# A change to a kernel

A Trainium2 kernel in raw Bass. Each change is traced through the code before it is run; then its result is given, and at the end why.

## The inputs

From the reference program:

~~~python
D_MODEL = 1024
BATCH = 1
SEQ = 256
DEPTH = 2
GRID_W = 64
CTX_LEN = 256
LN_EPS = 1e-5
D_CONV = 512
CONV_WIDTH = 31
N_Q_HEADS = 8
N_KV_HEADS = 2
HEAD_DIM = 64
WINDOW = 128
BLOCK = 128
ROPE_BASE = 10000.0
D_ATTN = N_Q_HEADS * HEAD_DIM
D_KV = N_KV_HEADS * HEAD_DIM
N_MLSTM_HEADS = 4
MLSTM_HEAD_DIM = 128
D_MLSTM = N_MLSTM_HEADS * MLSTM_HEAD_DIM
CHUNK = 64
N_GATE_COLS = 2 * 2 * N_MLSTM_HEADS
N_BRANCHES = 3
IN_SPLITS = (2 * D_CONV, D_ATTN, D_KV, D_KV, D_MLSTM, D_MLSTM, D_MLSTM, D_MLSTM, N_GATE_COLS, N_BRANCHES * D_MODEL)
D_IN = 2 * D_CONV + D_ATTN + 2 * D_KV + 4 * D_MLSTM + N_GATE_COLS + N_BRANCHES * D_MODEL
N_EXPERTS = 16
N_GROUPS = 4
EXPERTS_PER_GROUP = N_EXPERTS // N_GROUPS
TOP_K = 2
D_EXPERT = 512
kernel_name = "hybrid_conv_swa_mlstm_moe_dit"
_drawn_inputs = setup_inputs
def setup_inputs(seed: int = 0) -> dict:
    key = jax.random.key(seed)
    ks = iter(jax.random.split(key, 40))
    f32 = jnp.float32
    def nrm(shape, scale):
        return jax.random.normal(next(ks), shape, f32) * scale
    D = D_MODEL
    beta = (8.0 * DEPTH) ** -0.25
    f_bias = jnp.linspace(3.0, 6.0, N_MLSTM_HEADS, dtype=f32)
    ig_b = nrm((DEPTH, 2, N_MLSTM_HEADS), 0.1)
    fg_b = f_bias + nrm((DEPTH, 2, N_MLSTM_HEADS), 0.1)
    return {
        "x": nrm((BATCH, SEQ, D), 1.0),
        "c": nrm((BATCH, D), 1.0),
        "ctx": nrm((BATCH, CTX_LEN, D), 1.0),
        "c_ctx": nrm((D,), 1.0),
        "ln_in_g": 1.0 + nrm((D,), 0.02),
        "ln_in_b": nrm((D,), 0.02),
        "w_router": nrm((D, N_EXPERTS), D ** -0.5),
        "b_router": nrm((N_EXPERTS,), 0.01),
        "w_mod": nrm((DEPTH, D, 6 * D), D ** -0.5),
        "b_mod": nrm((DEPTH, 6 * D), 0.02),
        "w_in": nrm((DEPTH, D, D_IN), D ** -0.5),
        "conv_w": nrm((DEPTH, CONV_WIDTH, D_CONV), CONV_WIDTH ** -0.5),
        "conv_b": nrm((DEPTH, D_CONV), 0.02),
        "conv_ln_g": 1.0 + nrm((DEPTH, D_CONV), 0.02),
        "conv_ln_b": nrm((DEPTH, D_CONV), 0.02),
        "w_a_out": nrm((DEPTH, D_CONV, D), D_CONV ** -0.5),
        "attn_sink": nrm((DEPTH, N_Q_HEADS), 0.5),
        "w_b_out": nrm((DEPTH, D_ATTN, D), D_ATTN ** -0.5),
        "mlstm_gate_b": jnp.stack([ig_b, fg_b], axis=2),
        "mlstm_norm_g": 1.0 + nrm((DEPTH, D_MLSTM), 0.02),
        "w_c_out": nrm((DEPTH, D_MLSTM, D), D_MLSTM ** -0.5),
        "w_out": nrm((DEPTH, D, D), beta * D ** -0.5),
        "ln1_g": 1.0 + nrm((DEPTH, D), 0.02),
        "ln1_b": nrm((DEPTH, D), 0.02),
        "moe_w_gu": nrm((DEPTH, N_EXPERTS, D, 2 * D_EXPERT), D ** -0.5),
        "moe_w_dn": nrm((DEPTH, N_EXPERTS, D_EXPERT, D), beta * D_EXPERT ** -0.5),
        "ln2_g": 1.0 + nrm((DEPTH, D), 0.02),
        "ln2_b": nrm((DEPTH, D), 0.02),
    }
def setup_inputs(seed=0):
    import zlib
    import numpy as np
    out = dict(_drawn_inputs(seed))
    spreads = {}
    factors = {'conv_b': 6.042,
     'conv_ln_g': 7.382,
     'conv_ln_b': 8.0,
     'attn_sink': 22.82,
     'mlstm_norm_g': 7.351}
    for name, (base, spread) in spreads.items():
        noise = np.random.default_rng([zlib.crc32(name.encode()), seed]).standard_normal(out[name].shape)
        drawn = base * np.exp(spread * noise) if base else spread * noise
        out[name] = __import__('jax').numpy.asarray(drawn.astype(out[name].dtype))
    for name, factor in factors.items():
        out[name] = (out[name] * factor).astype(out[name].dtype)
    return out
~~~

## The kernel

This version passes the check below. Parts that the changes do not touch are left out, as marked.

~~~python
from contextlib import ExitStack
import numpy as np
import concourse.bass as bass
from concourse import mybir
F32 = mybir.dt.float32
ALU = mybir.AluOpType
ACT = mybir.ActivationFunctionType
AX_X = mybir.AxisListType.X
P = 128
D = 1024
KD = D // P
DEPTH = 2
S_LAT, S_CTX = 256, 256
T = S_LAT + S_CTX
TT = T // P
D_CONV, TAPS = 512, 31
PAD = TAPS // 2
CT = D_CONV // P
NQ, NKV, DH = 8, 2, 64
NH, MH = 4, 128
WINDOW, GRID_W, ROPE_BASE = 128, 64, 10000.0
NE, NG, EPG, DE, TOP_K = 16, 4, 4, 512, 2
# ... lines 23 to 28 left out
NS = 6
# ... lines 30 to 34 left out
SH1, SC1, G1, SH2, SC2, G2 = 0, 8, 16, 24, 32, 40
N_MOD = 6 * KD
UNITS = [(h, d) for h in range(NH) for d in range(2)]
def token_tiles(layer):
    return TT if layer < DEPTH - 1 else S_LAT // P
def attention_units(layer):
# ... lines 41 to 46 stand in the diff
        full = [(P, 2 * P)] if d == 0 else []
    elif s == 1:
# ... lines 49 to 63 left out
    return out
def blocks(layer):
# ... lines 66 to 75 stand in the diff
        order += [("v", l), ("ig", l)]
        order += [("qk", l, t) for t in (4, 5, 0, 1, 2, 3)]
# ... lines 78 to 99 stand in the diff
        order += [("g2", l, c) for c in range(4)]
        order += [("count", l)]
# ... lines 102 to 111 left out
    partner = np.arange(P) + np.where(second, -nf, nf)
    perm = np.zeros((P, P), np.float32)
    perm[partner, np.arange(P)] = 1.0
# ... lines 115 to 128 left out
def build(nc, a, out):
    order, place = psum_order()
    with ExitStack() as ctx:
        def sb(name, shape):
            return ctx.enter_context(nc.sbuf_tensor(name, shape, F32))
# ... lines 134 to 136 left out
        arena = sb("arena", [P, KD, T])
        upad = sb("upad", [P, CT, 2, S_LAT + 2 * PAD])
        convT = sb("convT", [P, CT, T])
        qkT = sb("qkT", [P, 6, T])
        v_tok = sb("v_tok", [P, TT, NKV * DH])
# ... lines 142 to 144 left out
        yab = sb("yab", [P, 8, T])
        wgate = sb("wgate", [P, KD, P])
        wrouter = sb("wrouter", [P, KD, NE])
        ident = sb("ident", [P, P])
        perm = sb("perm", [P, P])
        before = sb("before", [P, P])
        block_row = sb("block_row", [1, 32])
        rope = sb("rope", [P, 2, S_LAT])
# ... lines 153 to 160 stand in the diff
        modT = sb("modT", [P, DEPTH, N_MOD, 2])
        gate_bias = sb("gate_bias", [P, DEPTH])
# ... lines 163 to 166 left out
        gate_cols = sb("gate_cols", [P, 8, 64])
# ... lines 168 to 171 left out
        mv = sb("mv", [P, TT, 2])
        sd = sb("sd", [P, TT])
# ... lines 174 to 179 stand in the diff
        r_sel = sb("r_sel", [P, TT, NE])
# ... lines 181 to 197 left out
        n_blocks = [blocks(l) for l in range(DEPTH)]
# ... lines 199 to 204 stand in the diff
        s_buf = arena
        w_buf = arena
# ... lines 207 to 225 left out
        def sem(name):
            return ctx.enter_context(nc.semaphore(name))
        ready = [sem(f"psum_ready{b}") for b in range(BANKS)]
        drained = [sem(f"psum_drained{b}") for b in range(BANKS)]
        loaded = [sem(f"slot_loaded{s}") for s in range(NS)]
        k_copy_loaded = sem("k_copy_loaded")
        setup_loaded = sem("setup_loaded")
        x_loaded = sem("x_loaded")
        ln_loaded = sem("ln_rows_loaded")
        wgate_loaded = sem("wgate_loaded")
# ... lines 236 to 247 stand in the diff
        hc_ready, hsq_ready, hvar, hstd, hn_ready = (sem("head_centered"), sem("head_squares"), sem("head_var"),
                                                     sem("head_std"), sem("head_normed"))
        merged_ready = sem("merged_ready")
        ROLE = {"x0": 0, "x1": 1, "g": 2, "h": 3, "u": 4, "d0": 5, "d1": 6}
        blk_ready = {r: sem(f"block_{r}_ready") for r in ROLE}
        blk_drained = {r: sem(f"block_{r}_drained") for r in ROLE}
# ... lines 254 to 259 left out
        dve_chain, act_chain, out_sent = sem("dve_chain"), sem("act_chain"), sem("out_sent")
        def bank(*key):
            return psum[place[key][0]]
        def wait_ready(eng, *key):
            eng.wait_ge(ready[place[key][0]], place[key][1] + 1)
        def wait_bank(pe, *key):
            if place[key][1] > 0:
                pe.wait_ge(drained[place[key][0]], place[key][1])
        def wait_drained(eng, *key):
            eng.wait_ge(drained[place[key][0]], place[key][1] + 1)
        def ready_of(*key):
            return ready[place[key][0]]
        def drained_of(*key):
            return drained[place[key][0]]
# ... lines 274 to 284 left out
        def slot8(s):
            return ring[:, s, :].rearrange("p (k n) -> p k n", k=KD)
        def slot4(s):
            return ring[:, s, :].rearrange("p (k n) -> p k n", k=FT)
        stream = []
        for l in range(DEPTH):
# ... lines 291 to 299 stand in the diff
            used(("kk", l), ("qk", l, 5))
            for c in range(2):
                used(("q", l, c), ("qk", l, 2 * c + 1))
            for c in range(4):
                used(("mqk", l, c), ("mqk", l, 2 * c + 1))
            for c in range(2):
# ... lines 306 to 311 stand in the diff
                used(("bgb", l, j), ("bgb", l, last))
                used(("bgc", l, j), ("bgc", l, last))
# ... lines 314 to 325 left out
        index = {key: n for n, (key, _, _) in enumerate(stream)}
        def slot_of(*key):
            return index[key] % NS
        def wait_slot(eng, *key):
            eng.wait_ge(loaded[index[key] % NS], 32 * (index[key] // NS + 1))
        block = ctx.enter_context(nc.Block())
        @block.sync
        def _(sp):
            def load(key, offset=None):
                s = index[key] % NS
# ... lines 336 to 342 stand in the diff
                    j = key[2]
                    pairs = [(w8[:, :, g * P:(g + 1) * P],
                              win[l][:, :, C_A + g * D_CONV + j * P:C_A + g * D_CONV + (j + 1) * P]) for g in range(2)]
                elif kind == "v":
                    pairs = [(w8[:, 4 * g:4 * g + 4, 0:P], win[l][:, 4 * g:4 * g + 4, C_V:C_V + P]) for g in range(2)]
                elif kind == "kk":
                    copies = [(w8[:, :, (2 * g + r) * DH:(2 * g + r + 1) * DH],
                               win[l][:, :, C_K + g * DH:C_K + (g + 1) * DH]) for r in range(2) for g in range(NKV)]
                    pairs = copies[0:2]
                    for dst, src in copies[2:4]:
                        sp.dma_start(dst, src).then_inc(k_copy_loaded, 16)
                elif kind in ("q", "mqk", "mv", "mo"):
                    c0 = {"q": C_Q, "mqk": C_MQ, "mv": C_MV, "mo": C_MO}[kind] + 256 * key[2]
                    pairs = [(w8[:, 4 * g:4 * g + 4, :], win[l][:, 4 * g:4 * g + 4, c0:c0 + 256]) for g in range(2)]
                elif kind in ("bga", "bgb", "bgc"):
                    c0 = C_BG + "abc".index(kind[2]) * D + 256 * key[2]
                    pairs = [(w8[:, 4 * g:4 * g + 4, :], win[l][:, 4 * g:4 * g + 4, c0:c0 + 256]) for g in range(2)]
                elif kind == "yab":
                    c = slice(256 * key[2], 256 * key[2] + 256)
                    pairs = [(w8[:, 4 * g:4 * g + 4, :], wbr[l][g][:, :, c]) for g in range(2)]
                elif kind == "yc":
                    c = slice(256 * key[2], 256 * key[2] + 256)
                    pairs = [(w8[:, 2 * g:2 * g + 2, :], wbr[l][2][:, 2 * g:2 * g + 2, c]) for g in range(2)]
                elif kind == "out":
                    c = slice(256 * key[2], 256 * key[2] + 256)
                    pairs = [(w8[:, 4 * g:4 * g + 4, :], wout[l][:, 4 * g:4 * g + 4, c]) for g in range(2)]
                else:
                    e, x = offset, key[3]
                    half = int(x[1])
                    if x[0] == "d":
                        src = a["moe_w_dn"][l, e].rearrange("(k p) n -> p k n", p=P)[:, :, half * 512:half * 512 + 512]
                    else:
                        c = "gu".index(x[0]) * DE
                        src = a["moe_w_gu"][l, e].rearrange("(k p) n -> p k n", p=P)[:, 4 * half:4 * half + 4, c:c + DE]
                    pairs = [(w4[:, 2 * g:2 * g + 2, :], src[:, 2 * g:2 * g + 2, :]) for g in range(2)]
                for dst, src in pairs:
                    sp.dma_start(dst, src).then_inc(loaded[s], 16)
            def load_when_free(key, offset=None):
                n = index[key]
                if n >= NS:
                    sp.wait_ge(stream[n - NS][1], stream[n - NS][2])
                load(key, offset)
            def load_tokens(l, b, u):
                sp.dma_start(x_blk[:, u, :], xs[bass.ds(b * CAP, CAP), :]).then_inc(x_blk_loaded[u], 16)
            def expert(b):
                return sp.value_load(expert_id[0:1, bass.ds(b, 1)], min_val=0, max_val=NE - 1)
            keys = [key for key, _, _ in stream]
            at = 0
# ... lines 391 to 405 stand in the diff
                    e = expert(0)
                    for x in ("g0", "g1", "u0", "u1"):
                        load_when_free(("moe", l, 0, x), e)
                    sp.wait_ge(scattered, 16 * sum(2 * token_tiles(x) for x in range(l + 1)))
# ... lines 410 to 469 left out
        def _(pool):
# ... lines 471 to 510 left out
            for l in range(DEPTH):
# ... lines 512 to 515 left out
                for typ in range(2):
                    for d in range(2):
                        c = C_MG + 8 * d + 4 * typ
# ... lines 519 to 525 stand in the diff
                    for u, (b0, b1) in enumerate(((0, nb // 2), (nb // 2, nb))):
                        pool.dma_start(rows[:, b0:b1, :], zeros.unsqueeze(1).broadcast_to([P, b1 - b0, D]))\
                            .then_inc(y_stored[u], 16)
                for which, (g, b) in enumerate((("ln1_g", "ln1_b"), ("ln2_g", "ln2_b"))):
                    if which == 0:
                        wait_ready(pool, "bgc", l, KD - 1)
# ... lines 532 to 544 left out
        n_att = [0, len(attention_units(0)), len(attention_units(0)) + len(attention_units(1))]
        @block.tensor
        def _(pe):
            def mm(dst, lhsT, rhs, start=True, stop=True):
                return nc.tensor.matmul(dst, lhsT, rhs, start=start, stop=stop)
            def done(ins, *key):
                ins.then_inc(ready_of(*key), 1)
            pe.wait_ge(setup_loaded, SETUP)
            prep = bank("prep")
            n_small = N_MOD + 12
# ... lines 555 to 561 stand in the diff
                    last = nc.tensor.transpose(prep[:, o:o + TAPS], cw_rows[:, l, j * P:(j + 1) * P],
                                               ident[0:TAPS, 0:TAPS])
            done(last, "prep")
# ... lines 565 to 589 stand in the diff
                        wait_bank(pe, which and "tr2" or "tr1", l, k)
# ... lines 591 to 599 left out
                def by_channel(w, cols, width, *key):
                    wait_bank(pe, *key)
                    for k in range(KD):
                        last = mm(bank(*key)[:, 0:width], w[:, k, cols:cols + P], uT[:, k, 0:width], k == 0, k == KD - 1)
                    done(last, *key)
# ... lines 605 to 627 left out
                for t in range(6):
                    wait_drained(pe, "qk", l, t)
                    wait_bank(pe, "perm", l, t)
                    done(mm(bank("perm", l, t)[:, 0:S_LAT], perm[:, :], qkT[:, t, 0:S_LAT]), "perm", l, t)
                for c in range(4):
# ... lines 633 to 639 stand in the diff
                        for h in range(tiles // 2):
                            wait_bank(pe, kind, l, c, h)
                            for t in (2 * h, 2 * h + 1):
                                for k in range(KD):
# ... lines 644 to 665 stand in the diff
                    if i < len(units):
                        qt, h = units[i]
                        k0, k1 = key_range(qt)
# ... lines 669 to 681 left out
                    if 0 <= i - 3 < len(units):
                        m = i - 3
                        qt, h = units[m]
                        k0, k1 = key_range(qt)
                        if m == 0:
                            wait_drained(pe, "v", l)
# ... lines 688 to 698 stand in the diff
                    for h in range(TT // 2):
                        wait_drained(pe, "mv", l, c, h)
                for i in range(len(UNITS) + 2):
# ... lines 702 to 713 left out
                    if 0 <= i - 2 < len(UNITS):
# ... lines 715 to 717 left out
                        for half in range(nt // 2):
                            wait_bank(pe, "hv", l, m, half)
                            for t in (2 * half, 2 * half + 1):
                                tiles = scan_tiles(t, d)
                                for s in tiles:
                                    o = (t % 2) * (MH + 1)
                                    last = mm(bank("hv", l, m, half)[:, o:o + MH + 1],
# ... lines 725 to 730 stand in the diff
                    for t in range(nt):
# ... lines 732 to 744 stand in the diff
                    wab, wc = slot8(slot_of("yab", l, j // 2)), slot8(slot_of("yc", l, j // 2))
                    for key, w, k0, y, y0 in (("ya", wab, 0, yab, 0), ("yb", wab, 4, yab, 4), ("yc_", wc, 0, yc, 0)):
# ... lines 747 to 750 left out
                        for k in range(4):
                            last = mm(bank(key, l, j)[:, 0:n], w[:, k0 + k, cols:cols + P], y[:, y0 + k, 0:n],
# ... lines 753 to 758 stand in the diff
                        for j in range(4):
                            last = mm(bank(*key)[:, j * P:(j + 1) * P],
                                      modT[:, l, first + 4 * (c % 2) + j, c // 2:c // 2 + 1].broadcast_to([P, P]),
                                      ident[:, :])
# ... lines 763 to 772 stand in the diff
                                last = mm(bank("out", l, c, h)[:, (t % 2) * 256:(t % 2 + 1) * 256],
# ... lines 774 to 866 left out
        def _(act):
            chain = [0]
            def link(ins):
                chain[0] += 1
                ins.then_inc(act_chain, 1)
                act.wait_ge(act_chain, chain[0])
# ... lines 873 to 875 left out
            def norm_std(first, tiles):
                act.wait_ge(ln_var, first)
                f(sd[:, 0:tiles], mv[:, 0:tiles, 1], ACT.Sqrt, bias=eps[:, :]).then_inc(ln_std, 1)
            act.wait_ge(consts_set, 1)
            norm_std(1, TT)
# ... lines 881 to 887 stand in the diff
                        wait_ready(act, key, l, k)
# ... lines 889 to 894 left out
                for j in range(CT):
# ... lines 896 to 898 left out
                    f(arena[:, 4 + j % 2, 0:n], bank("gate", l, j)[:, 0:n], ACT.Sigmoid).then_inc(drained_of("gate", l, j), 1)
                wait_ready(act, "v", l)
                f(v_tok[:, :, :], bank("v", l)[:, :].rearrange("p (t d) -> p t d", t=TT), ACT.Copy)\
                    .then_inc(drained_of("v", l), 1)
                for t in (4, 5, 0, 1, 2, 3):
# ... lines 904 to 909 stand in the diff
                    f(mqk[:, t, 0:w], bank("mqk", l, t)[:, 0:w], ACT.Copy,
                      scale=1.0 if t < 4 else K_SCALE).then_inc(drained_of("mqk", l, t), 1)
                for c in range(2):
                    for h in range(TT // 2):
                        wait_ready(act, "mv", l, c, h)
                        key = ("mv", l, c, h)
# ... lines 916 to 921 stand in the diff
                        wait_ready(act, *key)
                        f(mo_tok[:, 2 * h:2 * h + 2, 2 * c:2 * c + 2, :],
                          bank(*key)[:, :].rearrange("p (t g d) -> p t g d", t=2, g=2), ACT.Sigmoid)\
# ... lines 925 to 932 stand in the diff
                for j in range(CT):
                    f(yab[:, j, 0:n], convT[:, j, 0:n], ACT.Silu, bias=smallT[:, l, N_MOD + 8 + j:N_MOD + 9 + j],
                      scale=smallT[:, l, N_MOD + 4 + j:N_MOD + 5 + j]).then_inc(ya_ready, 1)
# ... lines 936 to 941 left out
                for i in range(len(units) + 2):
# ... lines 943 to 950 left out
                    if 0 <= i - 2 < len(units):
                        m = i - 2
                        k0, k1 = key_range(units[m][0])
                        wait_ready(act, "PT", l, m)
                        if m >= 2:
# ... lines 956 to 961 stand in the diff
                    act.wait_ge(tri_ready, len(UNITS) * l + i + 1)
# ... lines 963 to 1027 left out
        def _(dve):
            v = nc.vector
            chain = [0]
            def link(ins):
                chain[0] += 1
                ins.then_inc(dve_chain, 1)
                dve.wait_ge(dve_chain, chain[0])
# ... lines 1035 to 1042 left out
            wait_ready(dve, "prep")
            prep = bank("prep")
            v.tensor_copy(smallT[:, :, :], prep[:, 0:120].rearrange("p (l c) -> p l c", l=DEPTH))
            v.tensor_copy(cT[:, :, :], prep[:, 120:136].rearrange("p (c k) -> p k c", c=2)).then_inc(c_ready, 1)
# ... lines 1047 to 1052 stand in the diff
                    link(v.bn_stats(st[:, t, 6:12], H[:, t, 512:1024]))
                    last = v.bn_aggr(mv[:, t, :], st[:, t, :])
# ... lines 1055 to 1058 left out
                for t in range(tiles):
                    link(v.tensor_scalar(H[:, t, :], H[:, t, :], mv[:, t, 0:1], rstd[:, t:t + 1], ALU.subtract, ALU.mult))
                    link(v.tensor_tensor(H[:, t, :], H[:, t, :], ln_g, ALU.mult))
                    v.tensor_tensor(H[:, t, :], H[:, t, :], ln_b, ALU.add).then_inc(h_ready, 1)
            dve.wait_ge(x_loaded, 32)
            layer_norm(0, TT)
            for l in range(DEPTH):
# ... lines 1066 to 1078 stand in the diff
                        wait_ready(dve, key, l, k)
                        for c in range(max(1, tiles // 2)):
# ... lines 1081 to 1099 left out
                for w in range(TAPS):
                    for j in range(CT):
                        src = upad[:, j, 0:streams, w:w + S_LAT]
# ... lines 1103 to 1108 left out
                    if w < TAPS - 1:
# ... lines 1110 to 1122 stand in the diff
                    .then_inc(drained_of("mean", l), 1)
                wait_drained(dve, "var", l)
                link(v.reciprocal(yab[:, 0, 0:n], yab[:, 0, 0:n]))
                v.tensor_tensor(convT[:, :, 0:n], convT[:, :, 0:n],
                                yab[:, 0:1, 0:n].broadcast_to([P, CT, n]), ALU.mult).then_inc(scaled_ready, 1)
# ... lines 1128 to 1150 left out
                link(v.tensor_tensor(grow[0:64, 3, :], grow[0:64, 3, :], grow[0:64, 0, :], ALU.add))
                link(v.tensor_scalar(grow[0:64, 0, :], grow[0:64, 0, :], -1.0, None, ALU.mult))
# ... lines 1153 to 1162 stand in the diff
                        qt, h = units[i]
                        k0, k1 = key_range(qt)
# ... lines 1165 to 1168 left out
                        if k0 == 0:
                            ins = v.scalar_tensor_tensor(s_buf[:, b, :], bank("S", l, i)[:, :], A_SCALE, band[:, qt, :],
                                                         ALU.mult, ALU.add)
                        else:
                            ins = v.tensor_scalar(s_buf[:, b, k0:k1], bank("S", l, i)[:, k0:k1], A_SCALE, None, ALU.mult)
# ... lines 1174 to 1178 left out
                    if 0 <= i - 1 < len(units):
                        m = i - 1
                        b = m % 3
# ... lines 1182 to 1197 stand in the diff
                    wait_ready(dve, "bm", l, i)
# ... lines 1199 to 1214 left out
                def outputs(i):
                    h, d = UNITS[i]
                    r = 32 * d + h
                    for half in range(nt // 2):
# ... lines 1219 to 1225 left out
                        for t in range(2):
                            dst = hacc[:, 2 * half + t, h, :]
                            src = b[:, t * (MH + 1):t * (MH + 1) + MH]
                            if d == 0:
                                last = v.tensor_scalar(dst, src, den[:, 2, t:t + 1], None, ALU.mult)
                            else:
                                last = v.scalar_tensor_tensor(dst, src, den[:, 2, t:t + 1], dst, ALU.mult, ALU.add)
# ... lines 1233 to 1246 stand in the diff
                link(v.tensor_scalar(hs[:, 0], hs[:, 0], 1.0 / MH, None, ALU.mult))
# ... lines 1248 to 1250 left out
                v.tensor_reduce(hs[:, 1], hsq[:, 0:nt], AX_X, ALU.add).then_inc(hvar, 1)
# ... lines 1252 to 1259 left out
                for j in range(KD):
                    for b, (key, gkey) in enumerate((("ya", "bga"), ("yb", "bgb"), ("yc_", "bgc"))):
# ... lines 1262 to 1264 left out
                        v.tensor_tensor(dst, bank(key, l, j)[:, 0:n], sig[:, 3 * (j % 2) + b, 0:n], ALU.mult)\
                            .then_inc(drained_of(key, l, j), 1)
# ... lines 1267 to 1269 left out
                        if b == 2:
# ... lines 1271 to 1278 stand in the diff
                        key = ("out", l, c, h)
# ... lines 1280 to 1415 left out
~~~

## The check

Each version is built for the chip and then run in the instruction-level simulator with its race detector on. The run must end, and the outputs must be finite and agree with the reference within bounds. A version can fail by a data race, a semaphore race, a deadlock, NaN or inf, wrong values, a read of memory that it has not written, or a refusal by the build. The simulator fills memory that was never written with NaN and refuses most reads of bytes that still belong to an earlier tile.

## Change 1, to the kernel above

~~~diff
--- before.py
+++ after.py
@@ -41,6 +41,11 @@
     return [(qt, h) for qt in range(token_tiles(layer)) for h in range(NQ)]
 def key_range(qt):
     return (0, T) if qt < S_LAT // P else (S_LAT, T)
+MOD_FIRST = 8
+def later_modulation(layer):
+    if layer:
+        return []
+    return [(0, n) for n in range(MOD_FIRST, N_MOD // 2)] + [(1, n) for n in range(N_MOD // 2)]
 def scan_ranges(s, d, n):
     lat, ctx = (0, 2 * P), None
     if s == 0:
@@ -66,10 +71,10 @@
     tokens = token_tiles(layer) * P
     return (TOP_K * tokens - NE) // CAP + NE
 def psum_order():
-    order = [("prep",)]
+    order = [("prep",)] + [("mod", 0, n) for n in range(MOD_FIRST)]
     for l in range(DEPTH):
         nt = token_tiles(l)
-        order += [("mod", l)]
+        later = later_modulation(l)
         order += [("tr1", l, k) for k in range(KD)]
         for j in range(CT):
             order += [("val", l, j), ("gate", l, j)]
@@ -78,22 +83,31 @@
         order += [("perm", l, t) for t in range(6)]
         order += [("mqk", l, t) for t in range(8)]
         order += [("mv", l, c, h) for c in range(2) for h in range(TT // 2)]
+        order += [("mean", l)]
         order += [("mo", l, c, h) for c in range(2) for h in range(nt // 2)]
-        order += [("mean", l), ("var", l), ("cols", l)]
+        order += [("var", l)]
         n = len(attention_units(l))
         for i in range(n + 3):
             order += [("S", l, i)] if i < n else []
             order += [("PT", l, i - 2)] if 0 <= i - 2 < n else []
             order += [("PV", l, i - 3)] if 0 <= i - 3 < n else []
+            order += [("mod",) + later[i]] if i < len(later) and i < n else []
+        order += [("yb_rows", l, t) for t in range(nt)]
+        order += [("cols", l)]
+        later = later[n:]
         n = len(UNITS)
         for i in range(n + 2):
             order += [("bm", l, i)] if i < n else []
             order += [("st", l, i - 1, s) for s in range(TT)] if 0 <= i - 1 < n else []
             order += [("hv", l, i - 2, t) for t in range(nt // 2)] if 0 <= i - 2 < n else []
+            order += [("mod",) + later[i]] if i < len(later) else []
+        order += [("bga", l, 0), ("bgb", l, 0), ("bgc", l, 0)]
         order += [("yc", l, h) for h in range(NH)]
-        order += [(b, l, j) for j in range(KD) for b in ("bga", "bgb", "bgc", "ya", "yb", "yc_")]
+        for j in range(KD):
+            order += [(b, l, j) for b in ("bga", "bgb", "bgc")] if j else []
+            order += [(b, l, j) for b in ("ya", "yb", "yc_")]
         order += [("g1", l, c) for c in range(4)]
-        order += [("out", l, c, h) for c in range(4) for h in range(nt // 2)]
+        order += [("out", l, c, h) for h in range(nt // 2) for c in range(4)]
         order += [("tr2", l, k) for k in range(KD)]
         order += [("router", l)]
         order += [("nat", l, t, h) for t in range(nt) for h in range(2)]
@@ -153,8 +167,6 @@
         band = sb("band", [P, 2, T])
         tri = sb("tri", [P, 2, P])
         ones_mean = sb("ones_mean", [P, P])
-        small_rows = sb("small_rows", [N_MOD + 12, DEPTH, P])
-        c_rows = sb("c_rows", [16, P])
         smallT = sb("smallT", [P, DEPTH, N_MOD + 12])
         cT = sb("cT", [P, KD, 2])
         cwT = sb("cwT", [P, DEPTH, CT, TAPS])
@@ -174,6 +186,7 @@
         rstd = sb("rstd", [P, TT])
         a_max = sb("a_max", [P, 3, 2])
         a_sum = sb("a_sum", [P, 3, 4])
+        a_rden = sb("a_rden", [P, 4, 1])
         den = sb("den", [P, 3, 2])
         hstat = sb("hstat", [P, 4, TT * NH])
         r_sc = sb("r_sc", [P, TT, NE])
@@ -199,6 +212,8 @@
         xs = nc.dram_tensor("xs", [(n_blocks[0] + 2) * CAP, D], F32).ap()
         ys = nc.dram_tensor("ys", [n_blocks[0] * CAP, D], F32).ap()
         cw_rows = arena[0:TAPS, 0:DEPTH, :]
+        small_rows = arena[0:N_MOD + 12, 2, 0:DEPTH * P].rearrange("r (l c) -> r l c", l=DEPTH)
+        c_rows = arena[0:16, 3, 0:P]
         flat = arena[:, :, :].rearrange("p a b -> p (a b)")
         sq = flat[:, 0:CT * T].rearrange("p (a b) -> p a b", a=CT)
         grow = arena
@@ -236,12 +251,12 @@
         wgate_cleared = sem("wgate_cleared")
         consts_set = sem("consts_set")
         c_ready = sem("c_ready")
-        mod_slot_used = sem("mod_slot_used")
         h_ready = sem("h_ready")
         ln_var, ln_std = sem("ln_var"), sem("ln_std")
         conv_ready, sq_ready, scaled_ready, ya_ready = (sem("conv_ready"), sem("conv_squares"), sem("conv_scaled"),
                                                         sem("ya_ready"))
         rope_ready = sem("rope_ready")
+        yb_done = sem("attention_done")
         gate_x, gate_l, gate_m, gate_em = sem("gate_negabs"), sem("gate_softplus"), sem("gate_m"), sem("gate_exp_m")
         s_ready, p_exp, p_ready = sem("scores_ready"), sem("probs_exp"), sem("probs_ready")
         tri_ready = sem("tri_ready")
@@ -291,9 +306,8 @@
             nt = token_tiles(l)
             def used(key, last):
                 stream.append((key, ready_of(*last), place[last][1] + 1))
-            for n in range(N_MOD // 2 - 1):
-                stream.append((("mod", l, n), mod_slot_used, l * (N_MOD // 2 - 1) + n + 1))
-            used(("mod", l, N_MOD // 2 - 1), ("mod", l))
+            for n in range(MOD_FIRST if l == 0 else 0):
+                used(("mod", l, n), ("mod", l, n))
             for j in range(CT):
                 used(("a", l, j), ("gate", l, j))
             used(("v", l), ("v", l))
@@ -306,6 +320,8 @@
                 used(("mv", l, c), ("mv", l, c, TT // 2 - 1))
             for c in range(2):
                 used(("mo", l, c), ("mo", l, c, nt // 2 - 1))
+            for x in later_modulation(l):
+                used(("mod",) + x, ("mod",) + x)
             for j in range(KD // 2):
                 last = 2 * j + 1
                 used(("bga", l, j), ("bga", l, last))
@@ -336,7 +352,7 @@
                 w8, w4 = slot8(s), slot4(s)
                 kind, l = key[0], key[1]
                 if kind == "mod":
-                    n = key[2] if offset is None else offset
+                    n = key[2]
                     src = wmod[l][:, :, bass.ds(n * 256, 256)]
                     pairs = [(w8[:, 0:4, :], src[:, 0:4, :]), (w8[:, 4:8, :], src[:, 4:8, :])]
                 elif kind == "a":
@@ -391,15 +407,7 @@
             while at < len(keys):
                 key = keys[at]
                 l = key[1]
-                if key[0] == "mod":
-                    for n in range(NS):
-                        load_when_free(("mod", l, n))
-                    with sp.Fori(1, N_MOD // 2 // NS) as i:
-                        for n in range(NS):
-                            sp.wait_ge(mod_slot_used, (i - 1) * NS + (l * (N_MOD // 2 - 1) + n + 1))
-                            load(("mod", l, n), i * NS + n)
-                    at += N_MOD // 2
-                elif key[0] == "moe":
+                if key[0] == "moe":
                     nb = n_blocks[l]
                     base = index[("moe", l, 0, "g0")]
                     sp.wait_ge(counted, l + 1)
@@ -519,7 +527,7 @@
                         r = 64 * typ + 32 * d
                         pool.dma_start(wgate[:, :, r:r + NH], win[l][:, :, c:c + NH]).then_inc(wgate_loaded, 16)
                 if l == 0:
-                    wait_ready(pool, "mod", 0)
+                    wait_ready(pool, "mod", 0, MOD_FIRST - 1)
                     pool.wait_ge(zeros_set, 1)
                     rows = xs.rearrange("(b p) d -> p b d", p=P)
                     nb = n_blocks[0] + 2
@@ -555,7 +563,7 @@
             for l in range(DEPTH):
                 nc.tensor.transpose(prep[:, l * n_small:(l + 1) * n_small], small_rows[:, l, :],
                                     ident[0:n_small, 0:n_small])
-            nc.tensor.transpose(prep[:, 120:136], c_rows[:, :], ident[0:16, 0:16])
+            nc.tensor.transpose(prep[:, 120:136], c_rows, ident[0:16, 0:16])
             for l in range(DEPTH):
                 for j in range(CT):
                     o = 136 + (l * CT + j) * TAPS
@@ -565,25 +573,20 @@
             for l in range(DEPTH):
                 nt = token_tiles(l)
                 n = nt * P
-                pe.wait_ge(c_ready, 2)
-                wait_bank(pe, "mod", l)
-                b = bank("mod", l)
-                def modulation(i, last_iteration):
-                    for j in range(NS):
-                        m = index[("mod", l, j)]
-                        pe.wait_ge(loaded[m % NS], i * 32 + 32 * (m // NS + 1))
-                        w = slot8(m % NS)
-                        for half in range(2):
-                            for k in range(KD):
-                                last = mm(b[:, bass.ds(i * (4 * NS) + (4 * j + 2 * half), 2)],
-                                          w[:, k, half * P:(half + 1) * P], cT[:, k, :], k == 0, k == KD - 1)
-                        if last_iteration and j == NS - 1:
-                            done(last, "mod", l)
-                        else:
-                            last.then_inc(mod_slot_used, 1)
-                with pe.Fori(0, N_MOD // 2 // NS - 1) as i:
-                    modulation(i, False)
-                modulation(N_MOD // 2 // NS - 1, True)
+                def modulation(m, x):
+                    wait_slot(pe, "mod", m, x)
+                    wait_bank(pe, "mod", m, x)
+                    w = slot8(slot_of("mod", m, x))
+                    for half in range(2):
+                        for k in range(KD):
+                            last = mm(bank("mod", m, x)[:, 2 * half:2 * half + 2], w[:, k, half * P:(half + 1) * P],
+                                      cT[:, k, :], k == 0, k == KD - 1)
+                    done(last, "mod", m, x)
+                if l == 0:
+                    pe.wait_ge(c_ready, 2)
+                    for x in range(MOD_FIRST):
+                        modulation(0, x)
+                later = later_modulation(l)
                 def transposes(which, tiles):
                     first = h_base[2 * l + which] - (TT if (l, which) == (0, 0) else token_tiles(l - 1 + which))
                     for k in range(KD):
@@ -633,7 +636,8 @@
                     wait_slot(pe, "mqk", l, c)
                     for g in range(2):
                         by_channel(slot8(slot_of("mqk", l, c)), g * P, n if c < 2 else T, "mqk", l, 2 * c + g)
-                for kind, tiles in (("mv", TT), ("mo", nt)):
+                for kind, tiles, norm, src, src_ready in (("mv", TT, "mean", convT, conv_ready),
+                                                          ("mo", nt, "var", sq, sq_ready)):
                     for c in range(2):
                         wait_slot(pe, kind, l, c)
                         w = slot8(slot_of(kind, l, c))
@@ -644,22 +648,11 @@
                                     last = mm(bank(kind, l, c, h)[:, (t % 2) * 256:(t % 2 + 1) * 256],
                                               uT[:, k, t * P:(t + 1) * P], w[:, k, :], k == 0, k == KD - 1)
                             done(last, kind, l, c, h)
-                pe.wait_ge(conv_ready, l + 1)
-                wait_bank(pe, "mean", l)
-                for j in range(CT):
-                    last = mm(bank("mean", l)[:, 0:n], ones_mean[:, :], convT[:, j, 0:n], j == 0, j == CT - 1)
-                done(last, "mean", l)
-                pe.wait_ge(sq_ready, l + 1)
-                wait_bank(pe, "var", l)
-                for j in range(CT):
-                    last = mm(bank("var", l)[:, 0:n], ones_mean[:, :], sq[:, j, 0:n], j == 0, j == CT - 1)
-                done(last, "var", l)
-                pe.wait_ge(gate_em, l + 1)
-                wait_bank(pe, "cols", l)
-                for i in range(8):
-                    src = grow[0:64, 5 if i < 4 else 6, (i % 4) * P:(i % 4 + 1) * P]
-                    last = nc.tensor.transpose(bank("cols", l)[:, i * 64:(i + 1) * 64], src, ident[0:64, 0:64])
-                done(last, "cols", l)
+                    pe.wait_ge(src_ready, l + 1)
+                    wait_bank(pe, norm, l)
+                    for j in range(CT):
+                        last = mm(bank(norm, l)[:, 0:n], ones_mean[:, :], src[:, j, 0:n], j == 0, j == CT - 1)
+                    done(last, norm, l)
                 units = attention_units(l)
                 pe.wait_ge(rope_ready, 6 * (l + 1))
                 for i in range(len(units) + 3):
@@ -688,11 +681,26 @@
                         wait_drained(pe, "PT", l, m)
                         wait_bank(pe, "PV", l, m)
                         g = h // 4
-                        r = DH * (h % 2)
                         for kt in range(k0 // P, k1 // P):
-                            last = mm(bank("PV", l, m)[r:r + DH, 0:P], v_tok[:, kt, g * DH:(g + 1) * DH],
-                                      s_buf[:, 3 + m % 2, kt * P:(kt + 1) * P], kt == k0 // P, kt == k1 // P - 1)
+                            last = mm(bank("PV", l, m)[:, 0:DH], s_buf[:, 3 + m % 2, kt * P:(kt + 1) * P],
+                                      v_tok[:, kt, g * DH:(g + 1) * DH], kt == k0 // P, kt == k1 // P - 1)
                         done(last, "PV", l, m)
+                    if i < min(len(later), len(units)):
+                        modulation(*later[i])
+                for t in range(nt):
+                    wait_bank(pe, "yb_rows", l, t)
+                    wait_drained(pe, "PV", l, NQ * (t + 1) - 1)
+                    for c in range(4):
+                        last = nc.tensor.transpose(bank("yb_rows", l, t)[:, c * P:(c + 1) * P],
+                                                   convT[:, t, c * P:(c + 1) * P], ident[:, :])
+                    done(last, "yb_rows", l, t)
+                later = later[len(units):]
+                pe.wait_ge(gate_em, l + 1)
+                wait_bank(pe, "cols", l)
+                for i in range(8):
+                    src = grow[0:64, 5 if i < 4 else 6, (i % 4) * P:(i % 4 + 1) * P]
+                    last = nc.tensor.transpose(bank("cols", l)[:, i * 64:(i + 1) * 64], src, ident[0:64, 0:64])
+                done(last, "cols", l)
                 for t in range(8):
                     wait_drained(pe, "mqk", l, t)
                 for c in range(2):
@@ -725,6 +733,14 @@
                                               w_buf[:, 4 * (m % 2) + s, t * P:(t + 1) * P],
                                               mv_tok[:, s, h, :], s == tiles[0], s == tiles[-1])
                             done(last, "hv", l, m, half)
+                    if i < len(later):
+                        modulation(*later[i])
+                def branch_gates(j):
+                    for b in ("bga", "bgb", "bgc"):
+                        if j % 2 == 0:
+                            wait_slot(pe, b, l, j // 2)
+                        by_channel(slot8(slot_of(b, l, j // 2)), (j % 2) * P, n, b, l, j)
+                branch_gates(0)
                 pe.wait_ge(hn_ready, l + 1)
                 for h in range(NH):
                     wait_bank(pe, "yc", l, h)
@@ -732,13 +748,12 @@
                         last = nc.tensor.transpose(bank("yc", l, h)[:, t * P:(t + 1) * P], hacc[:, t, h, :], ident[:, :])
                     done(last, "yc", l, h)
                 pe.wait_ge(ya_ready, CT * (l + 1))
-                wait_drained(pe, "PV", l, len(units) - 1)
+                for t in range(nt):
+                    wait_drained(pe, "yb_rows", l, t)
                 for j in range(KD):
                     cols = (j % 2) * P
-                    for b in ("bga", "bgb", "bgc"):
-                        if j % 2 == 0:
-                            wait_slot(pe, b, l, j // 2)
-                        by_channel(slot8(slot_of(b, l, j // 2)), cols, n, b, l, j)
+                    if j:
+                        branch_gates(j)
                     if j % 2 == 0:
                         wait_slot(pe, "yab", l, j // 2)
                         wait_slot(pe, "yc", l, j // 2)
@@ -753,6 +768,8 @@
                                       k == 0, k == 3)
                         done(last, key, l, j)
                 def gate_rows(which, first):
+                    for x in range(first // 2, first // 2 + 4):
+                        wait_drained(pe, "mod", l, x)
                     for c in range(4):
                         key = ("g1" if which == 0 else "g2", l, c)
                         wait_bank(pe, *key)
@@ -763,10 +780,11 @@
                         done(last, *key)
                 gate_rows(0, G1)
                 pe.wait_ge(merged_ready, KD * (l + 1))
-                for c in range(4):
-                    wait_slot(pe, "out", l, c)
-                    w = slot8(slot_of("out", l, c))
-                    for h in range(nt // 2):
+                for h in range(nt // 2):
+                    for c in range(4):
+                        if h == 0:
+                            wait_slot(pe, "out", l, c)
+                        w = slot8(slot_of("out", l, c))
                         wait_bank(pe, "out", l, c, h)
                         for t in (2 * h, 2 * h + 1):
                             for k in range(KD):
@@ -881,7 +899,8 @@
             for l in range(DEPTH):
                 nt = token_tiles(l)
                 n = nt * P
-                wait_drained(act, "mod", l)
+                for x in range(MOD_FIRST):
+                    wait_drained(act, "mod", l, x)
                 def modulate(which, key, tiles):
                     sh, sc = (SH1, SC1) if which == 0 else (SH2, SC2)
                     for k in range(1, KD, 2):
@@ -904,6 +923,10 @@
                     w = T if t >= 4 else n
                     wait_ready(act, "qk", l, t)
                     f(qkT[:, t, 0:w], bank("qk", l, t)[:, 0:w], ACT.Copy).then_inc(drained_of("qk", l, t), 1)
+                for t in range(6):
+                    wait_ready(act, "perm", l, t)
+                    f(arena[:, t // 2, (t % 2) * S_LAT:(t % 2 + 1) * S_LAT], bank("perm", l, t)[:, 0:S_LAT], ACT.Copy)\
+                        .then_inc(drained_of("perm", l, t), 1)
                 for t in range(8):
                     w = n if t < 4 else T
                     wait_ready(act, "mqk", l, t)
@@ -916,6 +939,8 @@
                         f(mv_tok[:, 2 * h:2 * h + 2, 2 * c:2 * c + 2, 0:MH],
                           bank(*key)[:, :].rearrange("p (t g d) -> p t g d", t=2, g=2), ACT.Copy)\
                             .then_inc(drained_of(*key), 1)
+                wait_drained(act, "mean", l)
+                f(sq[:, :, 0:n], convT[:, :, 0:n], ACT.Square).then_inc(sq_ready, 1)
                 for c in range(2):
                     for h in range(nt // 2):
                         key = ("mo", l, c, h)
@@ -925,8 +950,6 @@
                             .then_inc(drained_of(*key), 1)
                 for u in range(2):
                     act.wait_ge(y_stored[u], 16)
-                wait_drained(act, "mean", l)
-                f(sq[:, :, 0:n], convT[:, :, 0:n], ACT.Square).then_inc(sq_ready, 1)
                 wait_ready(act, "var", l)
                 f(yab[:, 0, 0:n], bank("var", l)[:, 0:n], ACT.Sqrt, bias=eps[:, :]).then_inc(drained_of("var", l), 1)
                 act.wait_ge(scaled_ready, l + 1)
@@ -956,6 +979,10 @@
                             wait_ready(act, "PV", l, m - 2)
                         f(s_buf[:, 3 + m % 2, k0:k1], bank("PT", l, m)[:, k0:k1], ACT.Copy)\
                             .then_inc(drained_of("PT", l, m), 1)
+                for t in range(nt):
+                    wait_ready(act, "yb_rows", l, t)
+                    f(yab[:, 4:8, t * P:(t + 1) * P], bank("yb_rows", l, t)[:, :].rearrange("p (c q) -> p c q", c=4),
+                      ACT.Copy).then_inc(drained_of("yb_rows", l, t), 1)
                 for i in range(len(UNITS)):
                     h, d = UNITS[i]
                     r = 32 * d + h
@@ -1047,6 +1074,9 @@
             v.tensor_copy(cwT[:, :, :, :], prep[:, 136:136 + 8 * TAPS].rearrange("p (l j w) -> p l j w", l=DEPTH, j=CT))\
                 .then_inc(drained_of("prep"), 1)
             dve.wait_ge(drained_of("prep"), 1)
+            for sc in (SC1, SC2):
+                last = v.tensor_scalar(smallT[:, :, sc:sc + KD], smallT[:, :, sc:sc + KD], 1.0, None, ALU.add)
+            link(last)
             def layer_norm(which, tiles):
                 for t in range(tiles):
                     v.bn_stats(st[:, t, 0:6], H[:, t, 0:512])
@@ -1066,13 +1096,18 @@
                 nt = token_tiles(l)
                 n = nt * P
                 streams = nt // 2
-                wait_ready(dve, "mod", l)
-                link(v.tensor_tensor(modT[:, l, :, :], bank("mod", l)[:, 0:2 * N_MOD].rearrange("p (m c) -> p m c", c=2),
-                                     smallT[:, l, 0:N_MOD].unsqueeze(2).broadcast_to([P, N_MOD, 2]), ALU.add))
-                v.tensor_scalar(modT[:, l, SC1:SC1 + 8, :], modT[:, l, SC1:SC1 + 8, :], 1.0, None, ALU.add)
-                v.tensor_scalar(modT[:, l, SC2:SC2 + 8, :], modT[:, l, SC2:SC2 + 8, :], 1.0, None, ALU.add)\
-                    .then_inc(drained_of("mod", l), 1)
-                wait_drained(dve, "mod", l)
+                def modulation(m, x):
+                    wait_ready(dve, "mod", m, x)
+                    v.tensor_tensor(modT[:, m, 2 * x:2 * x + 2, :],
+                                    bank("mod", m, x)[:, 0:4].rearrange("p (m c) -> p m c", c=2),
+                                    smallT[:, m, 2 * x:2 * x + 2].unsqueeze(2).broadcast_to([P, 2, 2]), ALU.add)\
+                        .then_inc(drained_of("mod", m, x), 1)
+                if l == 0:
+                    for x in range(MOD_FIRST):
+                        modulation(0, x)
+                later = later_modulation(l)
+                for x in range(MOD_FIRST):
+                    wait_drained(dve, "mod", l, x)
                 def modulate(which, key, tiles):
                     sh, sc = (SH1, SC1) if which == 0 else (SH2, SC2)
                     for k in range(0, KD, 2):
@@ -1110,13 +1145,12 @@
                         link(last)
                 last.then_inc(conv_ready, 1)
                 for t in range(6):
-                    wait_ready(dve, "perm", l, t)
-                    v.tensor_tensor(arena[:, 6, 0:S_LAT], bank("perm", l, t)[:, 0:S_LAT], rope[:, 1, :], ALU.mult)\
-                        .then_inc(drained_of("perm", l, t), 1)
+                    wait_drained(dve, "perm", l, t)
+                    partner = arena[:, t // 2, (t % 2) * S_LAT:(t % 2 + 1) * S_LAT]
+                    v.tensor_tensor(partner, partner, rope[:, 1, :], ALU.mult)
                     link(v.tensor_tensor(qkT[:, t, 0:S_LAT], qkT[:, t, 0:S_LAT], rope[:, 0, :], ALU.mult))
-                    v.tensor_tensor(qkT[:, t, 0:S_LAT], qkT[:, t, 0:S_LAT], arena[:, 6, 0:S_LAT], ALU.add)\
-                        .then_inc(rope_ready, 1)
-                    dve.wait_ge(rope_ready, 6 * l + t + 1)
+                    v.tensor_tensor(qkT[:, t, 0:S_LAT], qkT[:, t, 0:S_LAT], partner, ALU.add).then_inc(rope_ready, 1)
+                dve.wait_ge(rope_ready, 6 * (l + 1))
                 wait_ready(dve, "mean", l)
                 v.tensor_tensor(convT[:, :, 0:n], convT[:, :, 0:n],
                                 bank("mean", l)[:, 0:n].unsqueeze(1).broadcast_to([P, CT, n]), ALU.subtract)\
@@ -1153,10 +1187,7 @@
                 reorder(negM_tok[:, :], grow[0:64, 0, :], True)
                 reorder(grow[0:64, 5, :], grow[0:64, 2, :], True)
                 reorder(grow[0:64, 4, :], grow[0:64, 3, :], True).then_inc(gate_m, 1)
-                wait_ready(dve, "cols", l)
-                v.tensor_copy(gate_cols[:, :, :], bank("cols", l)[:, :].rearrange("p (i r) -> p i r", i=8))\
-                    .then_inc(drained_of("cols", l), 1)
-                wait_drained(dve, "cols", l)
+                dve.wait_ge(gate_m, l + 1)
                 units = attention_units(l)
                 for i in range(len(units) + 3):
                     if i < len(units):
@@ -1182,16 +1213,23 @@
                         k0, k1 = key_range(units[m][0])
                         dve.wait_ge(p_exp, n_att[l] + m + 1)
                         link(v.tensor_tensor(a_sum[:, b, 2:3], a_sum[:, b, 0:1], a_sum[:, b, 1:2], ALU.add))
-                        link(v.reciprocal(a_sum[:, b, 3:4], a_sum[:, b, 2:3]))
-                        v.tensor_scalar(s_buf[:, b, k0:k1], s_buf[:, b, k0:k1], a_sum[:, b, 3:4], None, ALU.mult)\
-                            .then_inc(p_ready, 1)
+                        v.reciprocal(a_rden[:, m % 4, :], a_sum[:, b, 2:3]).then_inc(p_ready, 1)
                     if 0 <= i - 3 < len(units):
                         m = i - 3
                         qt, h = units[m]
-                        r = slice(DH * (h % 2), DH * (h % 2) + DH)
                         wait_ready(dve, "PV", l, m)
-                        v.tensor_copy(yab[r, 4 + h // 2, qt * P:(qt + 1) * P], bank("PV", l, m)[r, 0:P])\
-                            .then_inc(drained_of("PV", l, m), 1)
+                        dve.wait_ge(p_ready, n_att[l] + m + 1)
+                        if m == 0:
+                            dve.wait_ge(ya_ready, CT * (l + 1))
+                        v.tensor_scalar(convT[:, qt, h * DH:(h + 1) * DH], bank("PV", l, m)[:, 0:DH],
+                                        a_rden[:, m % 4, :], None, ALU.mult).then_inc(drained_of("PV", l, m), 1)
+                    if i < min(len(later), len(units)):
+                        modulation(*later[i])
+                later = later[len(units):]
+                wait_ready(dve, "cols", l)
+                v.tensor_copy(gate_cols[:, :, :], bank("cols", l)[:, :].rearrange("p (i r) -> p i r", i=8))\
+                    .then_inc(drained_of("cols", l), 1)
+                wait_drained(dve, "cols", l)
                 def triangles(i):
                     h, d = UNITS[i]
                     r = 32 * d + h
@@ -1233,14 +1271,14 @@
                         last.then_inc(drained_of("hv", l, i, half), 1)
                         wait_drained(dve, "hv", l, i, half)
                 for i in range(len(UNITS) + 2):
-                    if i == 0:
-                        dve.wait_ge(ya_ready, CT * (l + 1))
                     if i < len(UNITS):
                         triangles(i)
                     if 0 <= i - 1 < len(UNITS):
                         weights(i - 1)
                     if 0 <= i - 2 < len(UNITS):
                         outputs(i - 2)
+                    if i < len(later):
+                        modulation(*later[i])
                 hs = hstat[:, :, 0:NH * nt].rearrange("p a (t h) -> p a t h", t=nt)
                 hv = hacc[:, 0:nt]
                 link(v.tensor_reduce(hs[:, 0], hv, AX_X, ALU.add))
@@ -1271,8 +1309,8 @@
                             v.tensor_tensor(merged[:, j, 0:n], merged[:, j, 0:n], sig[:, 6, 0:n], ALU.add)\
                                 .then_inc(merged_ready, 1)
                             dve.wait_ge(merged_ready, l * KD + j + 1)
-                for c in range(4):
-                    for h in range(nt // 2):
+                for h in range(nt // 2):
+                    for c in range(4):
                         if (c, h) == (0, 0):
                             for x in range(4):
                                 wait_drained(dve, "g1", l, x)
~~~

### Trace

1. Hunks in order.
- `MOD_FIRST = 8`, `later_modulation`: a list of 16+24=40 (layer, n) pairs for layer 0, empty for layer 1.
- `psum_order`: mod becomes one entry per column block; mean, var, cols, bga/bgb/bgc 0 and out are reordered; `yb_rows` is new.
- `small_rows` and `c_rows` become views of arena slots 2 and 3; `a_rden` is new.
- Semaphores: `mod_slot_used` goes, `yb_done` comes.
- Stream and SP: mod loads are static; the Fori is gone.
- Pool waits for mod 7.
- PE: modulation, mean/var placement, PV orientation, `yb_rows`, late cols, `branch_gates(0)` before yc, out with h outer.
- ACT: perm drains into arena 0..2, Square earlier, `yb_rows` drain.
- DVE: +1 folded into `smallT`, rope from `partner`, `a_rden` scaling into `convT`, cols drain after attention, modulation in both loops, out order.

2. Does PE issue match `psum_order`? Start: prep, mod 0..7, tr1. Middle: mv, mean, mo, var, as the `kind, norm` loop issues them. Attention: S, PT, PV, then `("mod",)+later[i]` when `i < n`; PE has `if i < min(len(later), len(units))` last. Layer 0 has 32 units, so 32 mods go here and 8 remain. Then yb_rows, cols. The mLSTM loop has 10 trips and takes the 8 at i=0..7, after hv in both places. bga/bgb/bgc 0, yc and the rest agree; out is h outer on both PE and DVE. The orders match.

3. Weight slots. The layer 0 stream before moe is 8+16+40+20+4=88 entries, formerly 24+40=64; 88%6=4 and 64%6=4. Layer 1 had 64 and now has 40, so its moe base is 128 plus the moe entries both times. Slot phase is unchanged. Later mods stand after mo and before bga in the stream, as PE consumes them. With h outer, the four out slots are live together; four fit in `NS = 6`. The slot is freed by the last h (that line is left out), which is issued after the earlier h on PE.

4. Arena views at start. small_rows is partitions 0..59 of slot 2, columns 0..255; c_rows is slot 3; cw_rows is slots 0..1. They are disjoint. PE reads all of them after `SETUP`. The first printed overwrite of slots 0..2 is the ACT perm copy, after `wait_ready(act, "perm", ...)`, which is later on PE than prep. Ordered.

5. Modulation values. `bank[:, 2*half:2*half+2]` gives four columns, (m c) with c=2, added to `smallT[:, m, 2x:2x+2]`. Scale columns 8..15 and 32..39 received +1.0 once, after `dve.wait_ge(drained_of("prep"), 1)`, with `link(last)`. Half 1 opens with start after half 0 has closed; the Trainium skill's PSUM page says start clears bits, not data, so half 0 survives. tr1 needs channels 0..15, that is x=0..7, and both ACT and DVE wait for those. G1=16 needs x 8..11 and G2 needs 20..23, waited in `gate_rows`. SH2/SC2 (x 12..19) are written by DVE in layer 0's attention and mLSTM loops; tr2 needs `h_ready`, which DVE raises much later. Closed.

6. Rope. ACT writes `arena[:, t//2, ...]` for t=0..5, six disjoint halves. DVE waits drained, multiplies in place, links the next multiply, then adds. PE's read of qkT precedes perm ready. Could Square clobber `partner`? sq is slots 0..3, but Square follows mean drained, which DVE raises after `dve.wait_ge(rope_ready, 6 * (l + 1))`. Closed.

7. mean/var. PE waits `conv_ready`, issues mean, then mo, then waits `sq_ready`. ACT does the mv drains, mean drained, Square, then mo drains. DVE reaches mean after conv and rope; perm drains precede mv on ACT. No cycle. The `y_stored` wait now follows Square. Does zeros lie in arena 0..3? Its definition is left out. The wait still stands before the `yab[:, 0, ...]` write, so this stays a small risk.

8. Gates against attention. cols is now read after attention: grow rows 5 and 6. `s_buf` uses slots 0..4, so those rows survive. DVE overwrites slots 0..2 having waited only `gate_m`. ACT's exp to row 6 reads, by the printed `reorder(grow[0:64, 4, :], ...)`, row 4 as far as can be told; ACT itself writes slots 3 and 4 only after `wait_ready(act, "PT", l, m)`, which follows, through PE and DVE, ACT's own later `p_exp` increment. The exp line is left out. w_buf reaches slots 5 and 6 in the mLSTM loop, after DVE's `wait_drained(dve, "cols", l)`, and ACT waits `tri_ready`. Closed on printed lines.

9. PV. lhsT is P^T [k, 128 q], rhs is v [k, 64], output [128 q, 64]: legal and correct. Scaling comes after. `a_rden[m % 4]`: m=0 is written at i=1, read at i=3; at i=3 m=2 is written to slot 2; slot 0 is rewritten at i=5. The wait `p_ready >= n_att+m+1` covers the scalar read. PT starts on p_ready, and the reciprocal follows DVE's `p_exp` wait, so exp has landed.

10. convT reuse. PV writes `convT[:, qt, h*64..]` only after `ya_ready`, the last Silu read. For t=0, PE waits for PV 7; for t=3, PV 31. The transpose of c-block c gives channels 128c.., placed at `yab[:, 4+c]`, equal to the former h//2 layout. Each fits a 2 KiB bank. The removed `i == 0` ya_ready wait: if hacc shares convT, its first write follows hv ready, later on PE than yb_rows; the Silu reads are covered by m==0. Closed.

11. Deadlock, taking 8 banks (`BANKS` is left out; ROLE indexes seven). Attention makes four uses per trip, so S(10) needs S(8) drained by DVE in trip 8, which needs mod 7 from PE trip 7. mod 10 needs mod 8, drained at the end of DVE trip 8, which needs PV 5. Both are available. mLSTM at full load makes eight uses: hv(i-2) needs hv(i-3), drained in DVE trip i-1, before that trip's mod. Trip 1 to 2: st(1,0) falls on mod 0's bank, drained in DVE trip 0. Fine.

12. Tail. bg 0 takes three banks, yc four, ya the eighth; yb 0 reuses bga 0, drained by ACT once yc is through. bga ready implies hv is complete on PE, so a sig laid over w_buf would be safe. The last out item is still c=3 with the last h. SBUF shrinks.

13. Weighing: no fault is found in the printed lines. The riskiest new access is DVE's early write of `s_buf` slots 0..2 over grow, closed by row 4 being the only late gate input and `gate_m` ordering the rest; next is PV into convT, closed by `dve.wait_ge(ya_ready, CT * (l + 1))`. Left-out definitions (zeros, the gate exp) hold the remaining doubt. The forecast is a pass.

Verdict before the run: it passes the check (chance of passing: 77 in 100).

### Result

The version passed the check.

## Why change 1 passed

A near version failed with a data race:

~~~text
RaceCondition: Single-core race (core 0)
WRITE(arena) without proper synchronization with prior op READ(arena) which is DVE instruction #223, but this WRITE is only synchronized with DVE instructions through #222.
Prior Instruction I-7498 : DVE TensorCopy wait:S[dve_chain]>=62 out=[dt.float32@negM_tok_set:[[512, 32], [1, 256]]] in=[dt.float32@arena_set+256:[[4096, 32], [1, 256]]] 
[cut]
~~~

From that version to this one:

~~~diff
--- before.py
+++ after.py
@@ -1188,4 +1188,5 @@
                 reorder(grow[0:64, 5, :], grow[0:64, 2, :], True)
                 reorder(grow[0:64, 4, :], grow[0:64, 3, :], True).then_inc(gate_m, 1)
+                dve.wait_ge(gate_m, l + 1)
                 units = attention_units(l)
                 for i in range(len(units) + 3):
~~~

The delicate place is the reuse of `arena` by `grow` and `s_buf`. Before the change, `wait_ready(dve, "cols", l)` stood right after the three `reorder` calls. Its increment came from PE after `pe.wait_ge(gate_em, l + 1)`. By the semaphore names and the calls, `gate_em` likely came from ACT only after `gate_m`, so the wait also fenced DVE's own reorder reads. The change moves the `cols` read behind attention, and `s_buf[:, b, :]` writes into slots 0 to 2 follow those reads directly.

The added `dve.wait_ge(gate_m, l + 1)` replaces that fence. `gate_m` is raised by the last reorder instruction, and the VectorE queue is strict FIFO by the Trainium skill's PSUM page.

The near version differs only in lacking that line. Its message names a DVE TensorCopy reading `arena_set+256` into `negM_tok_set`, the call `reorder(negM_tok[:, :], grow[0:64, 0, :], True)`, and a later `arena` write synchronised only through #222, one short of #223. That write is likely the first score write to `s_buf`. The message supplies the deciding rule: a write needs proper synchronisation with the earlier read, here even though that read is DVE's own.

The later readers hold too: `cols` reads `grow` rows 5 and 6, and `s_buf` uses slots 0 to 4.

On a chip. No chip run of this version is shown, and a pass in the simulator leaves that open.

The trace in hindsight. The forecast was right. Steps 8 and 13 decided it: DVE overwrites slots 0 to 2 "having waited only `gate_m`", and 13 names that access as the riskiest. They do not spell out that the wait guards DVE's own `reorder` reads of rows 0, 2 and 3; the near run shows this for the read of row 0. Steps 3, 7, 8 and 11 leaned on left-out lines: the slot release for `out`, where `zeros` lies, the gate exponential, and the value of `BANKS`. The pass settles, in the simulator only, that no race or deadlock comes from them.

To carry over. When a change moves a cross-engine wait later, check which reads of its own engine that wait also fenced, and whether a new wait stands before the next write to the shared buffer.
